# A change to a kernel

A Trainium2 kernel in raw Bass for eight cores. Each change is traced through the code before it is run; then its result is given, and at the end why.

## The inputs

From the reference program:

~~~python
D_MODEL = 2048
BATCH = 4
SEQ = 2048
DEPTH = 1
DEC_BATCH = 128
DEC_SEQ = 1
RWKV_HEADS = 16
HEAD_SIZE = 64
RWKV_WIDTH = RWKV_HEADS * HEAD_SIZE
LORA_RANK = 64
LRU_WIDTH = 1024
LRU_BLOCKS = 16
LRU_BLOCK = LRU_WIDTH // LRU_BLOCKS
CONV_W = 4
LRU_C = 8.0
SHIFT_W = 3 * RWKV_WIDTH + 2 * LORA_RANK
IN_W = SHIFT_W + RWKV_WIDTH + 2 * LRU_WIDTH + 2 * D_MODEL
RMS_EPS = 1e-6
GN_EPS = 1e-5 * HEAD_SIZE
def setup_inputs(seed: int = 0) -> dict:
    key = jax.random.key(seed)
    ks = jax.random.split(key, 32)
    f32 = jnp.float32
    L = DEPTH
    def nrm(k, shape, scale):
        return jax.random.normal(k, shape, f32) * scale
    a_c = jax.random.uniform(ks[26], (L, LRU_WIDTH), f32, minval=0.9, maxval=0.999)
    a_base = a_c ** (1.0 / LRU_C)
    lru_lambda = jnp.log(a_base) - jnp.log1p(-a_base)
    return {
        "x_prompt": nrm(ks[0], (BATCH, SEQ, D_MODEL), 1.0),
        "x_sample": nrm(ks[1], (DEC_BATCH, DEC_SEQ, D_MODEL), 1.0),
        "state_shift": nrm(ks[2], (L, DEC_BATCH, SHIFT_W), 1.0),
        "state_wkv": nrm(ks[3], (L, DEC_BATCH, RWKV_HEADS, HEAD_SIZE, HEAD_SIZE), 0.3),
        "state_conv": nrm(ks[4], (L, DEC_BATCH, CONV_W - 1, LRU_WIDTH), 1.0),
        "state_lru": nrm(ks[5], (L, DEC_BATCH, LRU_WIDTH), 0.5),
        "norm_g": 1.0 + nrm(ks[6], (L, D_MODEL), 0.02),
        "w_in": nrm(ks[7], (L, D_MODEL, IN_W), D_MODEL ** -0.5),
        "rwkv_mu": jax.random.uniform(ks[8], (L, SHIFT_W), f32),
        "w_decay0": jax.random.uniform(ks[9], (L, RWKV_WIDTH), f32, minval=-5.0, maxval=-0.5),
        "w_decay_up": nrm(ks[10], (L, LORA_RANK, RWKV_WIDTH), 0.5 * LORA_RANK ** -0.5),
        "w_iclr0": nrm(ks[11], (L, RWKV_WIDTH), 0.3),
        "w_iclr_up": nrm(ks[12], (L, LORA_RANK, RWKV_WIDTH), LORA_RANK ** -0.5),
        "k_k": 0.85 + nrm(ks[13], (L, RWKV_WIDTH), 0.05),
        "k_a": 1.0 + nrm(ks[14], (L, RWKV_WIDTH), 0.05),
        "r_k": nrm(ks[15], (L, RWKV_HEADS, HEAD_SIZE), 0.1),
        "ln_x_g": 1.0 + nrm(ks[16], (L, RWKV_WIDTH), 0.02),
        "ln_x_b": nrm(ks[17], (L, RWKV_WIDTH), 0.02),
        "w_out_rwkv": nrm(ks[18], (L, RWKV_WIDTH, D_MODEL), RWKV_WIDTH ** -0.5),
        "conv_w": nrm(ks[19], (L, CONV_W, LRU_WIDTH), CONV_W ** -0.5),
        "conv_b": nrm(ks[20], (L, LRU_WIDTH), 0.02),
        "lru_gx_w": nrm(ks[21], (L, LRU_BLOCKS, LRU_BLOCK, LRU_BLOCK), LRU_BLOCK ** -0.5),
        "lru_gx_b": nrm(ks[22], (L, LRU_WIDTH), 0.02),
        "lru_ga_w": nrm(ks[23], (L, LRU_BLOCKS, LRU_BLOCK, LRU_BLOCK), LRU_BLOCK ** -0.5),
        "lru_ga_b": nrm(ks[24], (L, LRU_WIDTH), 0.02),
        "lru_lambda": lru_lambda,
        "w_out_lru": nrm(ks[25], (L, LRU_WIDTH, D_MODEL), LRU_WIDTH ** -0.5),
        "w_out": nrm(ks[27], (L, D_MODEL, D_MODEL), D_MODEL ** -0.5),
        "final_norm_g": 1.0 + nrm(ks[28], (D_MODEL,), 0.02),
    }
~~~

## The kernel

This version passes the check below. Parts that the changes do not touch are left out, as marked.

~~~python
import numpy as np
import concourse.bass as bass
import concourse.mybir as mybir
from concourse.bass_utils import run_bass_kernel_spmd
F32 = mybir.dt.float32
BF16 = mybir.dt.bfloat16
AF = mybir.ActivationFunctionType
ALU = mybir.AluOpType
AX = mybir.AxisListType
NCORES = 8
D = 2048
CW = 1024
INW = 10368
SHW = 3200
PT = 512
NS = 16
NCOL = PT + NS
NCH = 8
G0, MU0, WD0, WI0, KK0, KA0, RK0, LG0, LB0, CW0, CB0, GXB0, GAB0, LAM0, NPV = (
    0, 16, 41, 49, 57, 65, 73, 81, 89, 97, 129, 137, 145, 153, 161)
DSC = 0.6065306597126334
ROWS = [slice(0, 64), slice(64, 128)]
FULL = [False, False, True, True]
SAMP = [False, False, False, True]
RINGS = {"z": [0, 1], "m": [3, 4], "p": [2, 5, 6], "c": [7], "mz": [0, 1, 2], "my": [4, 5, 6], "mzs": [3], "mys": [7]}
NW = 6
NWO = 10
EARLY = 2
TILES = [8, 0, 1, 2, 3, 4, 5, 6, 7]
def unit(n):
    return n // 16 * 2 + n % 2, n % 16 // 2
class Plan:
    def __init__(self):
        self.steps = []
        self.order = {"P": [], "A": [], "D": []}
        self.bank = {}
        self.fills = [0] * 8
        self.turn = dict.fromkeys(RINGS, 0)
        self.blocks = []
        self.block = {}
        self.last = []
        self.num = {}
        self.count = {}
    def fix(self, key, b):
        self.bank.setdefault(key, []).append((b, self.fills[b]))
        self.fills[b] += 1
    def take(self, key, name, n=1):
        for _ in range(n):
            self.fix(key, RINGS[name][self.turn[name] % len(RINGS[name])])
            self.turn[name] += 1
    def use(self, name, where, key):
        if name not in self.block:
            self.block[name] = len(self.blocks)
            self.blocks.append((name, where))
            self.last.append(key)
        self.last[self.block[name]] = key
    def weights(self, st):
        k, p = st[:2]
        if k in COLUMN and st[-1] == 0:
            self.use((k, p // 2) + st[2:-1], COLUMN[k] + (st[3] * 8 if k == "z" else 0) + st[2], st[:-1])
        elif k == "z24":
            self.use((k, p // 2), 24, st)
        elif k == "ez":
            self.use(st[:3], 49 + st[2] * 16 + st[1], st[:3] + (2,))
    def add(self, *st):
        k = st[0]
        self.num[st] = self.count[k] = self.count.get(k, -1) + 1
# ... lines 68 to 80 left out
COLUMN = {"z": 0, "rg": 25, "lz": 33, "lg": 41}
WEIGHT = {"z": 2, "rg": 2, "lz": 2, "lg": 2, "h": 1.5, "g": 1.5, "y": 2, "kks": 2, "bos": 2, "pm": 3, "pv": 3, "lora": 1,
          "sb": 3}
LANES = {"ez": (31.0, 33.0), "xs": (1.0, 13.0), "z0": (-2.0, -1.64), "lora0": (-1.61, -1.561), "kk0": (-1.501, -1.154), "cl0": (-1.354, -1.305), "kkr0": (-1.305, -1.256), "av0": (-1.256, -1.158), "ex0": (-1.158, -1.06), "a0": (-1.0, -0.7), "t0": (-0.7, -0.288), "t40": (-0.288, -0.205), "t50": (-0.205, -0.164), "ta0": (-0.164, -0.081), "pp0": (-0.081, -0.04), "h0": (-0.2, 0.94), "lz0": (-0.23, 0.0), "lc0": (0.34, 0.39), "la0": (0.53, 0.585), "lh0": (0.585, 0.64), "z1": (-2.0, -1.67), "lora1": (-1.55, -1.512), "kk1": (-1.512, -1.399), "cl1": (-1.399, -1.362), "kkr1": (-1.362, -1.324), "av1": (-1.324, -1.248), "bo1": (-1.248, -1.105), "ex1": (-1.135, -1.06), "a1": (-1.03, -0.663), "t1": (-0.663, -0.297), "t41": (-0.297, -0.223), "t51": (-0.223, -0.187), "ta1": (-0.187, -0.113), "pp1": (-0.113, -0.077), "rt1": (-0.077, -0.04), "h1": (-0.2, 0.745), "y1": (0.745, 0.94), "sb1": (1.21, 1.535), "pm1": (1.535, 1.596), "rg1": (1.596, 1.758), "pv1": (1.758, 1.819), "pn1": (1.839, 1.88), "lg1": (0.6, 0.87), "lz1": (-0.23, 0.0), "lc1": (0.34, 0.45), "la1": (0.53, 0.585), "lh1": (0.585, 0.64), "lb0": (0.17, 0.17), "lb1": (0.17, 0.17)}
def lane(steps, name, n):
    first, last = LANES[name + str(unit(n)[0] // 2)]
    w = [0 if st[0] in ("sh", "rs", "lc", "lo") else WEIGHT.get(st[0], 1) for st in steps]
    out, done, mid = [], 0, first
    for st, v in zip(steps, w):
        mid = first + (last - first) * (done + v / 2) / max(sum(w), 1) if v else mid
        out.append((n + mid, st))
        done += v
    return out
def quarters(*key):
    return [key + (q,) for q in range(4)]
def unit_steps(n):
    p, hp = unit(n)
# ... lines 98 to 109 left out
    parts = {
        "z": z, "lora": [("lora", p, hp)], "kk": [("kk", p, hp), ("kks", p, hp)], "cl": [("cl", p, hp)],
        "kkr": [("kkr", p, hp)], "av": [("av", p, hp), ("km", p, hp)], "ex": [("ex", p, hp), ("b2", p, hp)], "a": a, "t": t,
        "t4": [("ly", p, hp, 4), ("lx", p, hp, 4, 0)], "t5": [("lx", p, hp, 5, 0)],
        "ta": [("ta", p, hp, 0), ("ta", p, hp, 1)], "pp": [("pp", p, hp)],
        "h": [("h0", p, hp), ("g", p, hp)] + [("h", p, hp, ch) for ch in range(NCH)],
# ... lines 116 to 127 left out
def xstage(p):
    return [("x", p, t) for t in range(4)] + [("xt", p, k) for k in range(16)]
class Work:
    def __init__(self, us, after, banks):
        self.us, self.after, self.banks = us, after, banks
        self.place = self.start = self.end = None
def worklist():
    w = {}
    def op(st, engine, us, *after, banks=()):
        w[st, engine] = Work(us, list(after), list(banks))
    for p in range(4):
        for t in range(5 if p == 3 else 4):
            st = ("x", p, t)
            back = ("x", p, t - 2) if t >= 2 or p in (0, 2) else ("x", p - 1, t + 2)
            if p >= 2:
                back = ("x", p, t - 1) if t else ("x", p - 1, 3)
            op(st, "S", 5, (back, "A"))
            op(st, "A", 4.5, (st, "S"), (("xt", p, 15) if t == 4 else ("xt", p - 1, 15), "P"))
        for k in range(16):
            st = ("xt", p, k)
            op(st, "P", 0.35, (("x", p, 3), "A"), banks=[("p", 1, 1, [(st, "D")])])
            op(st, "D", 0.5, (st, "P"))
        if p == 3:
            op(("xts", 3), "P", 0.8, (("x", 3, 4), "A"), banks=[("p", 1, 1, [(("xts", 3), "D")])])
            op(("xts", 3), "D", 0.5, (("xts", 3), "P"))
        st = ("z24", p)
# ... lines 154 to 162 left out
    for n in range(32):
        p, hp = unit(n)
        full, samp = FULL[p], SAMP[p]
        gs = range(2) if full else range(1)
        def of(k, *rest, back=0):
            return (k,) + (unit(n - back) if n >= back else ("-", n)) + rest
        def projection(k, g, done):
            for q in range(4):
                st = of(k, *g, q)
                banks = []
                if q == 0:
                    banks.append(("z", 1, 1, done[:1]))
                if q == 3 and (samp or k == "z" and g == (0,) and p == 2):
                    banks.append(("m", 1, 1, done[-1:]))
                op(st, "P", 0.9 + 0.6 * len(banks) * (q == 3), (of(k, *g, q - 1), "P"), (("z24", p), "P"), banks=banks)
        def pe(st, us, engine, us2, *after, ring="p", n=1, more=(), times=1):
            op(st, "P", us, *after, banks=[(ring, n, times, [(st, engine)])])
            op(st, engine, us2, (st, "P"), *more)
# ... lines 181 to 186 left out
            op(st, "A", 1.0 if samp else 0.69, (of("z", g, 3), "P"), done, (of("b2", back=1), "A"))
            op(st, "D", 1.1 + 0.4 * samp + 0.45 * (full and g == 2), (st, "A"), *([(of("tk", 1, back=2), "P")] if g == 2 else []))
        st = of("lora")
        op(st, "P", 0.8 if samp else 0.6, (("zl", p), "A"), banks=[("m", 2, 1 + samp, [(st, "A")])])
        op(st, "A", 2.0 if samp else 1.4, (st, "P"), done, (of("b2", back=1), "A"))
        op(of("kk"), "A", 0.74, (of("sh", 1), "D"), done, (of("b2", back=1), "A"))
        pe(of("kks"), 1.9, "D", 0.8, (of("kk"), "A"), ring="m", n=1 + samp)
# ... lines 194 to 202 left out
        op(of("ex"), "A", 1.3, (of("cl"), "D"), done)
        op(of("b2"), "A", 1.4 if samp else 0.2, (of("ex"), "A"), (of("km"), "D"), (of("sh", 2), "D"), (of("h", 7, back=3), "D"))
        op(of("b2"), "D", 2.1 if full else 1.4, (of("ex"), "A"), (of("km"), "D"), (of("rt", back=2), "D"), (of("tk", 1, back=2), "P"),
           (of("tk", 0, back=2), "P"), (of("am", 0, 1, back=2), "P"), (of("am", 0, 0, back=2), "P"))
        free = (of("ta", 1, back=1), "P")
        for x in (1, 0):
            for g in gs:
# ... lines 210 to 241 left out
        st = of("lc")
# ... lines 243 to 277 left out
    before = ("b2", 3, 7)
    for st in gate_steps():
        key = st[:4]
        done = [(key + (3,) if len(st) == 5 else st, "A")]
        banks = [] if st[-1] and len(st) == 5 else [("z" if len(st) == 5 else "m", 1, 1, done)]
# ... lines 283 to 285 left out
        before = st
    return w
def gate_steps():
    return [("ez", j, i) + x for j in range(EARLY) for i in range(2)
            for x in [(h, q) for h in range(2) for q in range(4)] + [(2,)]]
AHEAD, HOP = 0.3, 0.15
def planned():
    plan = Plan()
    z0 = LANES["z0"][0]
    rows = [(-9 + i / 32, st) for i, st in enumerate(xstage(0) + [("z24", 0), ("zl", 0)])]
    rows += [(z0 + i / 32, st) for i, st in enumerate(xstage(1) + [("z24", 1), ("zl", 1)] + [("st", i) for i in range(5)])]
    xs = xstage(2) + xstage(3) + [("x", 3, 4), ("xts", 3)]
    rows += [(LANES["xs"][0] + (LANES["xs"][1] - LANES["xs"][0]) * i / len(xs), st) for i, st in enumerate(xs)]
    rows += [(13.6, ("z24", 2)), (13.6, ("zl", 2)), (13.9, ("z24", 3)), (13.9, ("zl", 3))]
# ... lines 300 to 303 left out
    work = worklist()
    waiting = {e: {} for e in "PADGS"}
    begun = {}
    for place, st in sorted(rows, key=lambda row: row[0]):
        plan.num[st] = plan.count[st[0]] = plan.count.get(st[0], -1) + 1
        begun[st] = None
        for e in "PADGS":
            if (st, e) in work:
                x = work[st, e]
                x.place, x.step = place, st
                x.after = [work[a] for a in x.after if a in work]
                waiting[e].setdefault(st[0], []).append(x)
    for x in work.values():
        x.banks = [(ring, n, times, [work[e] for e in empty]) for ring, n, times, empty in x.banks]
    free = dict.fromkeys("PADGS", 0.0)
    held = {}
    def empty(ring, now):
        return [b for b in RINGS[ring] if all(e.end is not None and e.end + HOP <= now for e in held.get(b, ()))]
    now = 0.0
    while any(waiting.values()):
        front = min(q[0].place for kinds in waiting.values() for q in kinds.values())
        idle = True
        for e, kinds in waiting.items():
            if free[e] > now:
                continue
# ... lines 329 to 387 left out
def build():
    nc = bass.Bass("TRN2", target_bir_lowering=False)
    plan = planned()
    pe, act, dve, pool, sp = nc.tensor, nc.scalar, nc.vector, nc.gpsimd, nc.sync
    def din(name, shape):
        return nc.dram_tensor(name, shape, F32, kind="ExternalInput").ap()
    def dout(name, shape):
        return nc.dram_tensor(name, shape, F32, kind="ExternalOutput").ap()
# ... lines 396 to 422 left out
    xrows = [xprev_d[0:512, :], xprev_d[512:1024, :], xown_d[0:512, :], xown_d[512:1024, :]]
    def sb(name, shape, dt):
        return nc.sbuf_tensor("s_" + name, shape, dt).__enter__()
    pb = [nc.psum_tensor("pb%d" % i, [128, 512], F32).__enter__() for i in range(8)]
    ident_f = sb("ident_f", [128, 128], F32)
    ident_b = sb("ident_b", [128, 128], BF16)
# ... lines 429 to 434 left out
    one = sb("one", [128, 1], F32)
# ... lines 436 to 443 left out
    lora_w = sb("lora_w", [128, CW], BF16)
    GXW = sb("GXW", [128, 8, 64], BF16)
    GAW = sb("GAW", [128, 8, 64], BF16)
# ... lines 447 to 457 left out
    rstd = sb("rstd", [128, 8], F32)
# ... lines 459 to 463 left out
    SA = sb("SA", [128, NS], F32)
    hlast = sb("hlast", [128, 16, 1], BF16)
    LW = sb("LW", [128, 2 * PT + NS], BF16)
    hTB = sb("hTB", [128, 16, 2 * PT + NS], BF16)
    HA = sb("HA", [128, 16, 2 * PT + NS], BF16)
    hTA = HA
    ORT, OGT = HA[:, 0:8, :], HA[:, 8:16, :]
    HT = [hTA, hTB]
    WB = [sb("WB%d" % i, [128, 16, 128], BF16) for i in range(NW)]
    AN = 25344
    ARENA = sb("ARENA", [128, AN], F32)
    at = [0]
    def carve(nbytes, dt=F32):
        o = at[0]
        at[0] += nbytes // 4
        assert at[0] <= AN, at[0]
        x = ARENA[:, o:o + nbytes // 4]
        return x if dt == F32 else x.bitcast(BF16)
    def blocks(nbytes, *shape):
        x = carve(nbytes, BF16)
        if len(shape) == 2:
            return x.rearrange("p (c l) -> p c l", l=shape[1])
        return x.rearrange("p (w c l) -> p w c l", c=shape[1], l=shape[2])
    xn = carve(4 * D * 2, BF16).rearrange("p (t d) -> p t d", t=4)
    XT0 = carve(D * 4)
    end = at[0]
    at[0] = 0
# ... lines 491 to 493 left out
    DG = carve(NS * 64 * 2, BF16)
    BONb = [carve(NCOL * 2, BF16) for _ in range(4)]
    RTP = [blocks(1024, NCH, 64) for _ in range(2)]
    assert at[0] <= end
    at[0] = end
    Rt, Kt, Vt, CL, AI, KM, T2, T1 = [carve(NCOL * 4) for _ in range(8)]
    RKV = [Rt, Kt, Vt]
# ... lines 501 to 504 left out
    XT1 = ARENA[:, lru0:lru0 + D]
    XS = carve(NS * 4)
    XCB = carve(NCOL * 2, BF16)
    ARP = [blocks(2048, NCH, 128) for _ in range(2)]
    KTP, BTP, VBP = [[blocks(1024, NCH, 64) for _ in range(2)] for _ in range(3)]
    states = at[0]
    TOKP = [blocks(3072, 3, NCH, 64) for _ in range(2)]
    AW = blocks(2048, 2, NCH, 64)
    MSKP = [blocks(2048, 2, NCH, 64) for _ in range(2)]
    MSBP = [blocks(2048, 2, NCH, 64) for _ in range(2)]
    XQ = [blocks(2048, 2, NCH, 64) for _ in range(2)]
    YL = [blocks(1024, NCH, 64) for _ in range(2)]
    TAUP = [blocks(2048, 2, NCH, 64) for _ in range(2)]
    PTP = [blocks(1024, NCH, 64) for _ in range(2)]
    HBP = [blocks((NCH + 1) * 128, NCH + 1, 64) for _ in range(2)]
    HD = [carve(64 * 4) for _ in range(2)]
    STIN = [ARENA[0:NS, states + o:states + o + w] for o, w in ((0, SHW), (SHW, 3072), (SHW + 3072, 1024))]
    at[0] = 0
    WOUT = [carve(D * 2, BF16) for _ in range(6)]
    assert at[0] == end
    GT = [[[carve(PT * 4) for _ in range(2)] + [carve(NS * 4)] for _ in range(2)] for _ in range(EARLY)]
    assert at[0] <= elem
    MT = carve(16 * (2 * PT + NS) * 2, BF16).rearrange("p (j c) -> p j c", j=16)
    WOB = [[blocks(2048, 8, 128) for _ in range(2)] for _ in range(2)]
    STG = [carve(PT * 4), LW[:].bitcast(F32)[:, 0:PT]]
    JUNK = [WOB[q // 2][q % 2].rearrange("p a b -> p (a b)").bitcast(F32) for q in range(4)]
    WOUT += [carve(D * 2, BF16) for _ in range(NWO - 6)]
    hflat = hTB[:].rearrange("p a b -> p (a b)").bitcast(F32)
    OUTB = [hflat[:, i * D:(i + 1) * D] for i in range(3)]
    FG = hflat[:, 3 * D:4 * D]
    def pv(off, i):
        return pvec[:, off + i:off + i + 1]
    def c3(t):
        return t[:, 0:PT].rearrange("p (c l) -> p c l", l=64)
    sems = {}
    def s(name):
        if name not in sems:
            sems[name] = nc.alloc_semaphore(name=name)
        return sems[name]
    def room(key, i=0):
        b, u = plan.bank[key][i]
        return s("done%d" % b), u
    def fill(key, i=0):
        return s("full%d" % plan.bank[key][i][0])
    def filled(key, i=0):
        b, u = plan.bank[key][i]
        return s("full%d" % b), u + 1
    def empty(key, i=0):
        return s("done%d" % plan.bank[key][i][0])
    def emptied(key, i=0):
        b, u = plan.bank[key][i]
        return s("done%d" % b), u + 1
    def num(*st):
        return plan.num[st]
    def ps(key, i=0):
        return pb[plan.bank[key][i][0]]
    def nu(p, hp):
        return p // 2 * 16 + hp * 2 + p % 2
    def fu(p, hp):
        return nu(p, hp) - 16
    def before(p, hp, k):
        return unit(nu(p, hp) - k)
    def ocols(p):
        return slice(p % 2 * PT, p % 2 * PT + width(p))
    def parts(p):
        return [slice(0, PT), slice(PT, NCOL)] if SAMP[p] else [slice(0, PT)]
    def width(p):
        return NCOL if SAMP[p] else PT
    def plan_am(p, hp, x):
        return [("am", p, hp, x, g) for g in (range(2) if FULL[p] else range(1))]
    def wslot(k):
        return WB[k % NW]
    def cols(p):
        return slice(p % 2 * PT, p % 2 * PT + PT)
    def program_pool():
# ... lines 580 to 583 left out
        def load(k):
            if k >= NW:
                pool.wait_ge(*filled(plan.last[k - NW], -1))
            if k < len(plan.blocks):
                where = w_in[plan.blocks[k][1]]
            else:
                where = wout_d[NWO + k - len(plan.blocks)]
            pool.dma_start(out=wslot(k)[:].rearrange("p a b -> p (a b)"), in_=where).then_inc(s("wb%d" % (k % NW)), 16)
        def load_branches(j):
            for i in range(2):
                if j >= 2:
                    pool.wait_ge(*filled(("my", j - 2, i), -1))
                pool.dma_start(out=WOB[j % 2][i].rearrange("p a b -> p (a b)"), in_=(worw_d, wolru_d)[i][j]).then_inc(
                    s("ab%d%d" % (j % 2, i)), 16)
            if 2 <= j < 2 + NWO:
                pool.dma_start(out=WOUT[j - 2], in_=wout_d[j - 2]).then_inc(s("ld_wo"), 16)
        for k in range(4):
            load(k)
        pool.dma_start(out=lora_w[0:64, :], in_=wdu_d[:, :]).then_inc(s("ld_lw"), 16)
        pool.dma_start(out=lora_w[64:128, :], in_=wiu_d[:, :]).then_inc(s("ld_lw2"), 16)
        for h2 in range(2):
            o = slice(h2 * 64, (h2 + 1) * 64)
            pool.dma_start(out=GXW[o, :, :], in_=gxw_d.rearrange("(hb h2) i j -> h2 i hb j", h2=2)[h2]).then_inc(s("ld_gx%d" % h2), 16)
            pool.dma_start(out=GAW[o, :, :], in_=gaw_d.rearrange("(hb h2) i j -> h2 i hb j", h2=2)[h2]).then_inc(s("ld_ga%d" % h2), 16)
        pool.memset(mask2[:], 1.0).then_inc(s("pset"), 1)
        pool.memset(maskY[:], 1.0).then_inc(s("pset"), 1)
        pool.wait_ge(s("pset"), 3)
# ... lines 611 to 614 left out
        pool.affine_select(out=maskY[0:64, :], in_=maskY[0:64, :], pattern=[[-1, 64]], compare_op=ALU.is_gt, fill=0.0,
                           base=0, channel_multiplier=1).then_inc(s("pset"), 1)
        pool.wait_ge(s("pset"), 4)
        pool.dma_start(out=mask2[64:128, :, :], in_=mask2[0:64, :, :]).then_inc(s("masks"), 16)
        pool.dma_start(out=maskY[64:128, :], in_=maskY[0:64, :]).then_inc(s("masksY"), 16)
        for k in range(4, NW):
            load(k)
        after = {}
        for k in range(NW, len(plan.blocks) + 16 - NWO):
            key = plan.last[k - NW]
            after.setdefault(key + (3,) if key[0] in ("z", "rg", "lz", "lg") else key, []).append(k)
        for st in plan.steps:
# ... lines 627 to 643 left out
            elif k == "fence":
                pool.wait_ge(s("fence"), 3)
                load_branches(0)
                load_branches(1)
            elif k == "my" and st[2] == 1 and st[1] < 14:
                load_branches(st[1] + 2)
    xload, used = {}, [0, 0]
    for st in plan.steps:
        if st[0] == "x":
            b = st[2] % 2 if st[1] < 2 else 0
            xload[st] = (b, used[b])
            used[b] += 1
    STP = [(0, 0, 16), (0, 16, 9), (1, 0, 16), (1, 16, 8), (2, 0, 8)]
    OT = [[(shcP[0][:], 25), (hcar[:], 8)], [(convc[:, q, :], 8) for q in range(3)]]
    OT += [[(Hf[:, hp, :], 64) for hp in range(g, g + 4)] for g in (0, 4)]
    for src, nblk in ((shiftOutT, 25), (hlruT, 8), (convT[:, :, 0, :], 8)):
        OT += [[(src[:, q, :], NS) for q in range(g, min(g + 4, nblk))] for g in range(0, nblk, 4)]
    def ot_dst(i):
        if i < 11:
            g = (i - 4) * 512
            return o_shs[:, g:min(g + 512, SHW)]
        g = (i - 11) % 2 * 512
        return o_lrus[:, g:g + 512] if i < 13 else o_convs[:, 2, g:g + 512]
# ... lines 667 to 670 left out
    def out_load(i):
        t = TILES[i]
        if t < 8:
            sp.dma_start(out=OUTB[i % 3], in_=xrows[2 + t // 4][t % 4 * 128:(t % 4 + 1) * 128, :]).then_inc(
                s("ld_ob%d" % (i % 3)), 16)
        else:
            sp.dma_start(out=OUTB[i % 3][0:NS, :], in_=xs_d[:, :]).then_inc(s("ld_ob%d" % (i % 3)), 16)
    def program_sp():
        sp.dma_start(out=pvec[:], in_=pvec_d[:, :]).then_inc(s("ld_pvec"), 16)
        sp.dma_start(out=flag[:], in_=flag_d[:, :]).then_inc(s("ld_flag"), 16)
        for st in plan.steps:
            k = st[0]
            p = st[1] if len(st) > 1 else 0
            if k == "x":
                t = st[2]
                b, c = xload[st]
                if p < 2:
                    if c:
                        sp.wait_ge(s("xn"), num("x", p, t) - 1)
                elif num("x", p, t) == 8:
                    sp.wait_ge(s("xn"), 7)
                else:
                    sp.wait_ge(s("xn"), num("x", p, t))
                if t < 4:
                    sp.dma_start(out=(XT0, XT1)[b], in_=xrows[p][t * 128:(t + 1) * 128, :]).then_inc(s("ld_x%d" % b), 16)
                else:
                    sp.dma_start(out=XT0[0:NS, :], in_=xs_d[:, :]).then_inc(s("ld_x0"), 16)
                if p == 0 and t == 3:
                    sp.dma_start(out=STIN[0], in_=sshift_d[:, :]).then_inc(s("ld_st0"), 16)
                    sp.dma_start(out=STIN[1], in_=sconv_d.rearrange("s j c -> s (j c)")).then_inc(s("ld_st1"), 16)
                    sp.dma_start(out=STIN[2], in_=slru_d[:, :]).then_inc(s("ld_st2"), 16)
            elif k == "sb" and st[3] == 0:
                hp = st[2]
# ... lines 704 to 752 left out
        sp.dma_start(out=o_convs[:, 0:2, :], in_=sconv_d[:, 1:3, :]).then_inc(s("o_small"), 16)
# ... lines 754 to 759 left out
    def program_pe():
        def ready(name):
            kb = plan.block[name]
            pe.wait_ge(s("wb%d" % (kb % NW)), 16 * (kb // NW + 1))
            return wslot(kb)
        def samples(key, i, wt, rhs, kcs=16):
            pe.wait_ge(*room(key, i))
            for kc in range(kcs):
                x = pe.matmul(ps(key, i)[:, 0:NS], lhsT=wt[:, kc, :], rhs=rhs[:, kc, 2 * PT:2 * PT + NS], start=(kc == 0),
                              stop=(kc == kcs - 1))
            x.then_inc(fill(key, i), 1)
        def head_sums(key, p, src, mat):
            for i, c in enumerate(parts(p)):
                pe.wait_ge(*room(key, i))
                pe.matmul(ps(key, i)[:, 0:c.stop - c.start], lhsT=mat[:], rhs=src[:, c], start=True,
                          stop=True).then_inc(fill(key, i), 1)
        def both(n=NCH, first=0):
            return [(ch, ROWS[h2]) for ch in range(first, first + n) for h2 in range(2)]
        pe.wait_ge(s("setup"), 1)
        for st in plan.order["P"]:
# ... lines 780 to 784 left out
            AR, KT, BT, VB, TOK, MSK, MSB, TAU, PT_, RT, HB = [x[u] for x in (
# ... lines 786 to 789 left out
            elif k == "xt":
                kk = st[2]
                if kk == 0:
                    pe.wait_ge(s("xn"), num("x", p, 3) + 1)
                pe.wait_ge(*room(st))
                pv_ = ps(st)[:].bitcast(BF16)
                for t in range(4):
                    i = pe.transpose(pv_[:, t * 128:(t + 1) * 128], xn[:, t, kk * 128:(kk + 1) * 128], ident_b[:])
                i.then_inc(fill(st), 1)
            elif k == "xts":
                pe.wait_ge(s("xn"), 17)
                pe.wait_ge(*room(st))
                pv_ = ps(st)[:].bitcast(BF16)
                for kk in range(16):
# ... lines 804 to 846 left out
            elif k == "lora":
                hp = st[2]
                pe.wait_ge(s("lwt"), p + 1)
                if n == 0:
                    pe.wait_ge(s("ld_lw"), 16)
                    pe.wait_ge(s("ld_lw2"), 16)
                m = 0
                for r in ROWS:
                    for c in [cols(p)] + ([slice(2 * PT, 2 * PT + NS)] if SAMP[p] else []):
                        pe.wait_ge(*room(st, m))
                        pe.matmul(ps(st, m)[:, 0:c.stop - c.start], lhsT=lora_w[r, hp * 128:(hp + 1) * 128],
                                  rhs=LW[r, c], start=True, stop=True).then_inc(fill(st, m), 1)
                        m += 1
            elif k == "kks":
                pe.wait_ge(s("sq"), n + 1)
                head_sums(st, p, T2, onesblk)
# ... lines 863 to 1086 left out
    def program_act():
# ... lines 1088 to 1092 left out
        for st in plan.order["A"]:
# ... lines 1094 to 1101 left out
            elif k == "x":
                t, xi = st[2], num(*st)
                b, before_ = xload[st]
                m, dst, c = (128, xn[:, t, :], xi % 8) if t < 4 else (NS, xn[:, 0, :], 0)
                src = (XT0, XT1)[b]
                act.wait_ge(s("ld_x%d" % b), 16 * (before_ + 1))
                if t == 4:
                    act.wait_ge(*filled(("xt", p, 15)))
                elif p:
                    act.wait_ge(*filled(("xt", p - 1, 15)))
                act.activation(out=dst[0:m, :], in_=src[0:m, :], func=AF.Square,
                               accum_out=ssq[0:m, c:c + 1]).then_inc(s("xs"), 1)
                act.wait_ge(s("xs"), xi + 1)
                act.activation(out=tq1[0:m, c:c + 1], in_=ssq[0:m, c:c + 1], func=AF.Ln, scale=1.0 / D,
                               bias=xeps[0:m, 0:1]).then_inc(s("xl"), 1)
                act.wait_ge(s("xl"), xi + 1)
                act.activation(out=rstd[0:m, c:c + 1], in_=tq1[0:m, c:c + 1], func=AF.Exp, scale=-0.5).then_inc(s("xr"), 1)
                act.wait_ge(s("xr"), xi + 1)
                act.activation(out=dst[0:m, :], in_=src[0:m, :], func=AF.Identity,
                               scale=rstd[0:m, c:c + 1]).then_inc(s("xn"), 1)
            elif k in ("z24", "sh"):
                blk = 24 if k == "z24" else st[3] * 8 + st[2]
                key = st if k == "z24" else ("z",) + st[1:]
                dst = T1 if k == "z24" else RKV[st[3]]
                if k == "sh" and n:
                    act.wait_ge(s("b2d"), n)
                    if samp and st[2]:
                        act.wait_ge(s("smp"), st[2])
                if k == "z24" and p >= 2:
                    act.wait_ge(*filled(("lora", p - 2, 7), -1))
                if samp:
                    act.wait_ge(*filled(key, 1))
# ... lines 1134 to 1137 left out
                act.activation(out=dst[:, 0:PT], in_=ps(key)[:, 0:PT], func=AF.Identity,
                               scale=omu[:, blk:blk + 1]).then_inc(s("zc24" if k == "z24" else "zc"), 1)
            elif k == "zl":
                act.wait_ge(s("shd24"), p + 1)
                c = slice(cols(p).start, cols(p).start + ncol)
                act.activation(out=LW[0:64, c], in_=T1[0:64, 0:ncol], func=AF.Tanh)
                act.copy(out=LW[64:128, c], in_=T1[64:128, 0:ncol]).then_inc(s("lwt"), 1)
            elif k == "lora":
                hp = st[2]
                i = 0
                for dst, off in ((CL, WD0), (AI, WI0)):
                    for c in parts(p):
                        act.wait_ge(*filled(st, i))
                        if i == 0 and n:
                            act.wait_ge(s("b2d"), n)
                            if samp and hp:
                                act.wait_ge(s("smp"), hp)
                        act.activation(out=dst[:, c], in_=ps(st, i)[:, 0:c.stop - c.start], func=AF.Sigmoid,
                                       bias=pv(off, hp)).then_inc(empty(st, i), 1)
                        i += 1
            elif k == "kk":
                hp = st[2]
                act.wait_ge(s("shd"), num("sh", p, hp, 1) + 1)
                act.activation(out=T2[:, 0:ncol], in_=Kt[:, 0:ncol], func=AF.Square, scale=pv(KK0, hp)).then_inc(
                    s("sq"), 1)
            elif k == "kkr":
# ... lines 1164 to 1179 left out
            elif k == "b2":
# ... lines 1181 to 1185 left out
                if samp:
                    SMP = SMP2[:, hp % 3]
# ... lines 1188 to 1357 left out
    def program_dve():
# ... lines 1359 to 1394 left out
        for st in plan.order["D"]:
# ... lines 1396 to 1400 left out
            AR, MSK, MSB, HB = ARP[u], MSKP[u], MSBP[u], HBP[u]
# ... lines 1402 to 1412 left out
                else:
                    dve.tensor_copy(out=(shiftT if which == 0 else hlruT)[:, g0:g0 + m, :],
                                    in_=ps(st)[:, 0:m * NS].rearrange("p (a s) -> p a s", s=NS)).then_inc(empty(st), 1)
            elif k == "xt":
                dve.wait_ge(*filled(st))
                dve.tensor_scalar(out=HT[p // 2][:, st[2], cols(p)], in0=ps(st)[:].bitcast(BF16)[:, 0:PT],
                                  scalar1=pv(G0, st[2]), scalar2=None, op0=ALU.mult).then_inc(empty(st), 1)
                if p == 1 and st[2] == 15:
                    for kk in range(13, 16):
                        dve.wait_ge(*emptied(("xt", p, kk)))
                    dve.tensor_copy(out=hlast[:], in_=hTA[:, :, 2 * PT - 1:2 * PT]).then_inc(s("hlast"), 1)
            elif k == "xts":
# ... lines 1425 to 1434 left out
            elif k in ("z24", "sh"):
# ... lines 1436 to 1443 left out
                if k == "sh" and st[3] == 2:
                    VB = VBP[u].rearrange("p c l -> p (c l)")
# ... lines 1446 to 1504 left out
            elif k == "b2":
                hp = st[2]
                dve.wait_ge(s("ep"), n + 1)
                dve.wait_ge(s("bv"), n + 1)
                dve.wait_ge(s("km"), n + 1)
                dve.tensor_tensor(out=AR[:, :, 0:64], in0=c3(T2), in1=EPt[:, :, 0:64], op=ALU.mult)
                if full:
                    dve.tensor_tensor(out=AR[:, :, 64:128], in0=c3(Rt), in1=EPt[:, :, 1:65], op=ALU.mult)
                dve.wait_ge(s("ex"), n + 1)
                dve.tensor_tensor(out=BTP[u], in0=c3(AI), in1=c3(CL), op=ALU.mult)
                dve.tensor_tensor(out=KTP[u], in0=c3(KM), in1=c3(CL), op=ALU.mult).then_inc(s("b2d"), 1)
            elif k == "am":
                x, g = st[3:]
# ... lines 1518 to 1581 left out
            elif k == "sb":
                hp, i5 = st[2:]
                SMP = SMP2[:, hp % 3]
# ... lines 1585 to 1763 left out
_CACHE = {}
def _pvec(inp):
    def colz(v):
        v = np.asarray(v, np.float32).reshape(-1)
        return v.reshape(-1, 128).T
    parts = [colz(inp["norm_g"][0]), colz(inp["rwkv_mu"][0]), colz(inp["w_decay0"][0]), colz(inp["w_iclr0"][0]),
             colz(inp["k_k"][0]), colz(inp["k_a"][0]), colz(inp["r_k"][0]), colz(inp["ln_x_g"][0]),
             colz(inp["ln_x_b"][0]), colz(inp["conv_w"][0]), colz(inp["conv_b"][0]), colz(inp["lru_gx_b"][0]),
             colz(inp["lru_ga_b"][0]), colz(inp["lru_lambda"][0])]
    pv = np.ascontiguousarray(np.concatenate(parts, axis=1), dtype=np.float32)
    assert pv.shape == (128, NPV), pv.shape
    return pv
def _blocks(w, rows, cols):
    w = np.asarray(w, np.float32)
    a, b = w.shape[0] // (rows * 128), w.shape[1] // cols
    w = w.reshape(a, rows, 128, b, cols).transpose(0, 3, 2, 1, 4)
    return np.ascontiguousarray(w.reshape(a, b, 128, rows * cols))
def kernel(**inp):
# ... lines 1782 to 1808 left out
    R = res.results
# ... lines 1810 to 1823 left out
~~~

## The check

Each version is built for the chip and then run in the instruction-level simulator with its race detector on. The run must end, and the outputs must be finite and agree with the reference within bounds. A version can fail by a data race, a semaphore race, a deadlock, NaN or inf, wrong values, a read of memory that it has not written, or a refusal by the build. The simulator fills memory that was never written with NaN and refuses most reads of bytes that still belong to an earlier tile.

## Change 1, to the kernel above

~~~diff
--- before.py
+++ after.py
@@ -138,15 +138,18 @@
     for p in range(4):
         for t in range(5 if p == 3 else 4):
             st = ("x", p, t)
-            back = ("x", p, t - 2) if t >= 2 or p in (0, 2) else ("x", p - 1, t + 2)
-            if p >= 2:
-                back = ("x", p, t - 1) if t else ("x", p - 1, 3)
-            op(st, "S", 5, (back, "A"))
+            if p < 2:
+                op(st, "S", 4.5, (("x", p - 1, t), "D"))
+                op(st, "A", 2.9, (st, "S"))
+                op(st, "D", 2.2, (st, "A"))
+                continue
+            back = ("x", p, t - 1) if t else ("x", p - 1, 3)
+            op(st, "S", 5, (back, "D" if p == 2 and t == 0 else "A"))
             op(st, "A", 4.5, (st, "S"), (("xt", p, 15) if t == 4 else ("xt", p - 1, 15), "P"))
         for k in range(16):
             st = ("xt", p, k)
-            op(st, "P", 0.35, (("x", p, 3), "A"), banks=[("p", 1, 1, [(st, "D")])])
-            op(st, "D", 0.5, (st, "P"))
+            op(st, "P", 0.35, (("x", p, 3), "A" if p >= 2 else "D"), banks=[("p", 1, 1, [(st, "D")])])
+            op(st, "D", 0.5, (st, "P"), *([(("st", i), "D") for i in range(5)] if p == 2 and k == 0 else []))
         if p == 3:
             op(("xts", 3), "P", 0.8, (("x", 3, 4), "A"), banks=[("p", 1, 1, [(("xts", 3), "D")])])
             op(("xts", 3), "D", 0.5, (("xts", 3), "P"))
@@ -187,7 +190,8 @@
             op(st, "A", 1.0 if samp else 0.69, (of("z", g, 3), "P"), done, (of("b2", back=1), "A"))
             op(st, "D", 1.1 + 0.4 * samp + 0.45 * (full and g == 2), (st, "A"), *([(of("tk", 1, back=2), "P")] if g == 2 else []))
         st = of("lora")
-        op(st, "P", 0.8 if samp else 0.6, (("zl", p), "A"), banks=[("m", 2, 1 + samp, [(st, "A")])])
+        op(st, "P", 0.8 if samp else 0.6, (("zl", p), "A"), banks=[("m", 2, 1, [(st, "A")])] + (
+            [("p", 1, 1, [(st, "A")])] if samp else []))
         op(st, "A", 2.0 if samp else 1.4, (st, "P"), done, (of("b2", back=1), "A"))
         op(of("kk"), "A", 0.74, (of("sh", 1), "D"), done, (of("b2", back=1), "A"))
         pe(of("kks"), 1.9, "D", 0.8, (of("kk"), "A"), ring="m", n=1 + samp)
@@ -203,6 +207,7 @@
         op(of("ex"), "A", 1.3, (of("cl"), "D"), done)
         op(of("b2"), "A", 1.4 if samp else 0.2, (of("ex"), "A"), (of("km"), "D"), (of("sh", 2), "D"), (of("h", 7, back=3), "D"))
         op(of("b2"), "D", 2.1 if full else 1.4, (of("ex"), "A"), (of("km"), "D"), (of("rt", back=2), "D"), (of("tk", 1, back=2), "P"),
+           *([(("xt", 1, 15), "P"), (("x", 1, 3), "D")] if n == 0 else []),
            (of("tk", 0, back=2), "P"), (of("am", 0, 1, back=2), "P"), (of("am", 0, 0, back=2), "P"))
         free = (of("ta", 1, back=1), "P")
         for x in (1, 0):
@@ -293,7 +298,8 @@
     plan = Plan()
     z0 = LANES["z0"][0]
     rows = [(-9 + i / 32, st) for i, st in enumerate(xstage(0) + [("z24", 0), ("zl", 0)])]
-    rows += [(z0 + i / 32, st) for i, st in enumerate(xstage(1) + [("z24", 1), ("zl", 1)] + [("st", i) for i in range(5)])]
+    rows += [(-8.9 + t / 32, ("x", 1, t)) for t in range(4)]
+    rows += [(z0 + i / 32, st) for i, st in enumerate(xstage(1)[4:] + [("z24", 1), ("zl", 1)] + [("st", i) for i in range(5)])]
     xs = xstage(2) + xstage(3) + [("x", 3, 4), ("xts", 3)]
     rows += [(LANES["xs"][0] + (LANES["xs"][1] - LANES["xs"][0]) * i / len(xs), st) for i, st in enumerate(xs)]
     rows += [(13.6, ("z24", 2)), (13.6, ("zl", 2)), (13.9, ("z24", 3)), (13.9, ("zl", 3))]
@@ -321,7 +327,7 @@
         return [b for b in RINGS[ring] if all(e.end is not None and e.end + HOP <= now for e in held.get(b, ()))]
     now = 0.0
     while any(waiting.values()):
-        front = min(q[0].place for kinds in waiting.values() for q in kinds.values())
+        front = min([q[0].place for kinds in waiting.values() for k, q in kinds.items() if k != "x"])
         idle = True
         for e, kinds in waiting.items():
             if free[e] > now:
@@ -505,6 +511,7 @@
     XT1 = ARENA[:, lru0:lru0 + D]
     XS = carve(NS * 4)
     XCB = carve(NCOL * 2, BF16)
+    early = at[0]
     ARP = [blocks(2048, NCH, 128) for _ in range(2)]
     KTP, BTP, VBP = [[blocks(1024, NCH, 64) for _ in range(2)] for _ in range(3)]
     states = at[0]
@@ -518,7 +525,8 @@
     PTP = [blocks(1024, NCH, 64) for _ in range(2)]
     HBP = [blocks((NCH + 1) * 128, NCH + 1, 64) for _ in range(2)]
     HD = [carve(64 * 4) for _ in range(2)]
-    STIN = [ARENA[0:NS, states + o:states + o + w] for o, w in ((0, SHW), (SHW, 3072), (SHW + 3072, 1024))]
+    XT2, XT3 = [ARENA[:, o:o + D] for o in (states + 2 * D, early)]
+    xn1 = ARENA[:, states:states + 2 * D].bitcast(BF16).rearrange("p (t d) -> p t d", t=4)
     at[0] = 0
     WOUT = [carve(D * 2, BF16) for _ in range(6)]
     assert at[0] == end
@@ -532,6 +540,7 @@
     hflat = hTB[:].rearrange("p a b -> p (a b)").bitcast(F32)
     OUTB = [hflat[:, i * D:(i + 1) * D] for i in range(3)]
     FG = hflat[:, 3 * D:4 * D]
+    STIN = [hflat[0:NS, o:o + w] for o, w in ((0, SHW), (SHW, 3072), (SHW + 3072, 1024))]
     def pv(off, i):
         return pvec[:, off + i:off + i + 1]
     def c3(t):
@@ -597,7 +606,7 @@
                     s("ab%d%d" % (j % 2, i)), 16)
             if 2 <= j < 2 + NWO:
                 pool.dma_start(out=WOUT[j - 2], in_=wout_d[j - 2]).then_inc(s("ld_wo"), 16)
-        for k in range(4):
+        for k in range(2):
             load(k)
         pool.dma_start(out=lora_w[0:64, :], in_=wdu_d[:, :]).then_inc(s("ld_lw"), 16)
         pool.dma_start(out=lora_w[64:128, :], in_=wiu_d[:, :]).then_inc(s("ld_lw2"), 16)
@@ -617,7 +626,8 @@
         pool.wait_ge(s("pset"), 4)
         pool.dma_start(out=mask2[64:128, :, :], in_=mask2[0:64, :, :]).then_inc(s("masks"), 16)
         pool.dma_start(out=maskY[64:128, :], in_=maskY[0:64, :]).then_inc(s("masksY"), 16)
-        for k in range(4, NW):
+        for k in range(2, NW):
+            pool.wait_ge(s("ld_x%d" % ((k - 1) % 4)), 16 * ((k - 1) // 4 + 1))
             load(k)
         after = {}
         for k in range(NW, len(plan.blocks) + 16 - NWO):
@@ -647,10 +657,10 @@
                 load_branches(1)
             elif k == "my" and st[2] == 1 and st[1] < 14:
                 load_branches(st[1] + 2)
-    xload, used = {}, [0, 0]
+    xload, used = {}, [0] * 4
     for st in plan.steps:
         if st[0] == "x":
-            b = st[2] % 2 if st[1] < 2 else 0
+            b = st[2] if st[1] < 2 else 0
             xload[st] = (b, used[b])
             used[b] += 1
     STP = [(0, 0, 16), (0, 16, 9), (1, 0, 16), (1, 16, 8), (2, 0, 8)]
@@ -686,16 +696,14 @@
                 b, c = xload[st]
                 if p < 2:
                     if c:
-                        sp.wait_ge(s("xn"), num("x", p, t) - 1)
-                elif num("x", p, t) == 8:
-                    sp.wait_ge(s("xn"), 7)
+                        sp.wait_ge(s("xn"), num("x", p, t) - 3)
                 else:
                     sp.wait_ge(s("xn"), num("x", p, t))
                 if t < 4:
-                    sp.dma_start(out=(XT0, XT1)[b], in_=xrows[p][t * 128:(t + 1) * 128, :]).then_inc(s("ld_x%d" % b), 16)
+                    sp.dma_start(out=(XT0, XT1, XT2, XT3)[b], in_=xrows[p][t * 128:(t + 1) * 128, :]).then_inc(s("ld_x%d" % b), 16)
                 else:
                     sp.dma_start(out=XT0[0:NS, :], in_=xs_d[:, :]).then_inc(s("ld_x0"), 16)
-                if p == 0 and t == 3:
+                if p == 1 and t == 3:
                     sp.dma_start(out=STIN[0], in_=sshift_d[:, :]).then_inc(s("ld_st0"), 16)
                     sp.dma_start(out=STIN[1], in_=sconv_d.rearrange("s j c -> s (j c)")).then_inc(s("ld_st1"), 16)
                     sp.dma_start(out=STIN[2], in_=slru_d[:, :]).then_inc(s("ld_st2"), 16)
@@ -794,7 +802,8 @@
                 pe.wait_ge(*room(st))
                 pv_ = ps(st)[:].bitcast(BF16)
                 for t in range(4):
-                    i = pe.transpose(pv_[:, t * 128:(t + 1) * 128], xn[:, t, kk * 128:(kk + 1) * 128], ident_b[:])
+                    x = xn1 if p == 1 else xn
+                    i = pe.transpose(pv_[:, t * 128:(t + 1) * 128], x[:, t, kk * 128:(kk + 1) * 128], ident_b[:])
                 i.then_inc(fill(st), 1)
             elif k == "xts":
                 pe.wait_ge(s("xn"), 17)
@@ -850,13 +859,16 @@
                 if n == 0:
                     pe.wait_ge(s("ld_lw"), 16)
                     pe.wait_ge(s("ld_lw2"), 16)
-                m = 0
-                for r in ROWS:
-                    for c in [cols(p)] + ([slice(2 * PT, 2 * PT + NS)] if SAMP[p] else []):
-                        pe.wait_ge(*room(st, m))
-                        pe.matmul(ps(st, m)[:, 0:c.stop - c.start], lhsT=lora_w[r, hp * 128:(hp + 1) * 128],
-                                  rhs=LW[r, c], start=True, stop=True).then_inc(fill(st, m), 1)
-                        m += 1
+                for m, r in enumerate(ROWS):
+                    pe.wait_ge(*room(st, m))
+                    pe.matmul(ps(st, m)[:, 0:PT], lhsT=lora_w[r, hp * 128:(hp + 1) * 128], rhs=LW[r, cols(p)], start=True,
+                              stop=True).then_inc(fill(st, m), 1)
+                if SAMP[p]:
+                    pe.wait_ge(*room(st, 2))
+                    for m, r in enumerate(ROWS):
+                        i = pe.matmul(ps(st, 2)[:, m * NS:(m + 1) * NS], lhsT=lora_w[r, hp * 128:(hp + 1) * 128],
+                                      rhs=LW[r, 2 * PT:2 * PT + NS], start=True, stop=True)
+                    i.then_inc(fill(st, 2), 1)
             elif k == "kks":
                 pe.wait_ge(s("sq"), n + 1)
                 head_sums(st, p, T2, onesblk)
@@ -1102,12 +1114,12 @@
             elif k == "x":
                 t, xi = st[2], num(*st)
                 b, before_ = xload[st]
-                m, dst, c = (128, xn[:, t, :], xi % 8) if t < 4 else (NS, xn[:, 0, :], 0)
-                src = (XT0, XT1)[b]
+                m, dst, c = (128, (xn1 if p == 1 else xn)[:, t, :], xi % 8) if t < 4 else (NS, xn[:, 0, :], 0)
+                src = (XT0, XT1, XT2, XT3)[b]
                 act.wait_ge(s("ld_x%d" % b), 16 * (before_ + 1))
                 if t == 4:
                     act.wait_ge(*filled(("xt", p, 15)))
-                elif p:
+                elif p >= 2:
                     act.wait_ge(*filled(("xt", p - 1, 15)))
                 act.activation(out=dst[0:m, :], in_=src[0:m, :], func=AF.Square,
                                accum_out=ssq[0:m, c:c + 1]).then_inc(s("xs"), 1)
@@ -1116,9 +1128,10 @@
                                bias=xeps[0:m, 0:1]).then_inc(s("xl"), 1)
                 act.wait_ge(s("xl"), xi + 1)
                 act.activation(out=rstd[0:m, c:c + 1], in_=tq1[0:m, c:c + 1], func=AF.Exp, scale=-0.5).then_inc(s("xr"), 1)
-                act.wait_ge(s("xr"), xi + 1)
-                act.activation(out=dst[0:m, :], in_=src[0:m, :], func=AF.Identity,
-                               scale=rstd[0:m, c:c + 1]).then_inc(s("xn"), 1)
+                if p >= 2:
+                    act.wait_ge(s("xr"), xi + 1)
+                    act.activation(out=dst[0:m, :], in_=src[0:m, :], func=AF.Identity,
+                                   scale=rstd[0:m, c:c + 1]).then_inc(s("xn"), 1)
             elif k in ("z24", "sh"):
                 blk = 24 if k == "z24" else st[3] * 8 + st[2]
                 key = st if k == "z24" else ("z",) + st[1:]
@@ -1127,6 +1140,8 @@
                     act.wait_ge(s("b2d"), n)
                     if samp and st[2]:
                         act.wait_ge(s("smp"), st[2])
+                if k == "z24" and p:
+                    act.wait_ge(s("lwt"), p)
                 if k == "z24" and p >= 2:
                     act.wait_ge(*filled(("lora", p - 2, 7), -1))
                 if samp:
@@ -1144,17 +1159,20 @@
                 act.copy(out=LW[64:128, c], in_=T1[64:128, 0:ncol]).then_inc(s("lwt"), 1)
             elif k == "lora":
                 hp = st[2]
-                i = 0
-                for dst, off in ((CL, WD0), (AI, WI0)):
-                    for c in parts(p):
-                        act.wait_ge(*filled(st, i))
-                        if i == 0 and n:
-                            act.wait_ge(s("b2d"), n)
-                            if samp and hp:
-                                act.wait_ge(s("smp"), hp)
-                        act.activation(out=dst[:, c], in_=ps(st, i)[:, 0:c.stop - c.start], func=AF.Sigmoid,
-                                       bias=pv(off, hp)).then_inc(empty(st, i), 1)
-                        i += 1
+                if n:
+                    act.wait_ge(s("b2d"), n)
+                    if samp and hp:
+                        act.wait_ge(s("smp"), hp)
+                for i, (dst, off) in enumerate(((CL, WD0), (AI, WI0))):
+                    act.wait_ge(*filled(st, i))
+                    act.activation(out=dst[:, 0:PT], in_=ps(st, i)[:, 0:PT], func=AF.Sigmoid, bias=pv(off, hp)).then_inc(
+                        empty(st, i), 1)
+                if samp:
+                    act.wait_ge(*filled(st, 2))
+                    for i, (dst, off) in enumerate(((CL, WD0), (AI, WI0))):
+                        x = act.activation(out=dst[:, PT:NCOL], in_=ps(st, 2)[:, i * NS:(i + 1) * NS], func=AF.Sigmoid,
+                                           bias=pv(off, hp))
+                    x.then_inc(empty(st, 2), 1)
             elif k == "kk":
                 hp = st[2]
                 act.wait_ge(s("shd"), num("sh", p, hp, 1) + 1)
@@ -1413,8 +1431,16 @@
                 else:
                     dve.tensor_copy(out=(shiftT if which == 0 else hlruT)[:, g0:g0 + m, :],
                                     in_=ps(st)[:, 0:m * NS].rearrange("p (a s) -> p a s", s=NS)).then_inc(empty(st), 1)
+            elif k == "x" and p < 2:
+                t, xi = st[2], num(*st)
+                dve.wait_ge(s("xr"), xi + 1)
+                dve.tensor_scalar(out=(xn, xn1)[p][:, t, :], in0=(XT0, XT1, XT2, XT3)[t], scalar1=rstd[:, xi:xi + 1],
+                                  scalar2=None, op0=ALU.mult).then_inc(s("xn"), 1)
             elif k == "xt":
                 dve.wait_ge(*filled(st))
+                if p == 2 and st[2] == 0:
+                    for i in range(5):
+                        dve.wait_ge(*emptied(("st", i)))
                 dve.tensor_scalar(out=HT[p // 2][:, st[2], cols(p)], in0=ps(st)[:].bitcast(BF16)[:, 0:PT],
                                   scalar1=pv(G0, st[2]), scalar2=None, op0=ALU.mult).then_inc(empty(st), 1)
                 if p == 1 and st[2] == 15:
@@ -1507,6 +1533,9 @@
                 dve.wait_ge(s("ep"), n + 1)
                 dve.wait_ge(s("bv"), n + 1)
                 dve.wait_ge(s("km"), n + 1)
+                if n == 0:
+                    dve.wait_ge(s("xn"), 8)
+                    dve.wait_ge(*filled(("xt", 1, 15)))
                 dve.tensor_tensor(out=AR[:, :, 0:64], in0=c3(T2), in1=EPt[:, :, 0:64], op=ALU.mult)
                 if full:
                     dve.tensor_tensor(out=AR[:, :, 64:128], in0=c3(Rt), in1=EPt[:, :, 1:65], op=ALU.mult)
~~~

### Trace

1. Hunks in order.
 - `worklist` x/xt: x for p<2 becomes S, A, D; `xt` follows D for p<2; `xt(2,0)` on D follows the five `st`.
 - lora banks: m×2, plus p×1 for sample units.
 - `b2` D at n=0 follows `xt(1,15)` P and `x(1,3)` D.
 - rows: `x(1,t)` moves to -8.9; `front` skips x.
 - Arena: `early`, XT2, XT3, xn1 are new views; STIN moves to `hflat`.
 - Pool: weight loads 2..5 wait on `ld_x*`.
 - SP: four x buffers, new `xn` thresholds, STIN loads at p=1, t=3.
 - PE: xn1 in `xt`; lora sample matmuls share one bank.
 - ACT: Identity dropped for p<2; z24 waits `lwt`; lora reordered.
 - DVE: new x branch, `st` wait, b2 wait.

2. Arena words. xn is 4096 and XT0 2048, so `end`=6144. From `early`: ARP 1024, KTP 512, BTP 512, VBP 512, so `states`=early+2560. XT3 = early..early+2048 covers exactly ARP, KTP and BTP, and not VBP. xn1 = states..+4096 covers TOKP 1536, AW 512, MSKP 1024, MSBP 1024. XT2 = states+4096..+6144 covers XQ 1024, YL 512 and TAUP[0] 512. HBP starts at states+7168, clear of all of these. The last carve ends at states+7872, unchanged by the diff. All three views stay below it. Lines 501 to 504 hold lru0 and are left out, so the gap between XT1 and `early` cannot be formed.

3. Can unit 0 overwrite these views too early? `sh` with g=2 writes VBP, which is outside. The first printed write to ARP/KTP/BTP is `b2` on DVE, and at n=0 it now waits `dve.wait_ge(s("xn"), 8)` and `dve.wait_ge(*filled(("xt", 1, 15)))`. The first covers XT1 to XT3 (DVE reads them; the ACT Square reads precede `xr`). The second covers PE's last read of xn1. Steps that need b2's output come after `b2d`, hence after both. The writers of TOKP and beyond are in unprinted lines; worklist lets b2 wait on `tk` and `am` of unit n-2, consistent with those steps reading b2's output.

4. Does the DVE self-wait on `xn` deadlock? It needs x(1,0..3) earlier in DVE order. The modelled edge `(("x", 1, 3), "D")` forces that, and the x queue is first in, first out. The `xt(1,15)` edge does the same for PE. Its p-ring banks need earlier DVE `xt` emptying, which the bank model carries. No cycle there.

5. x numbering. Row places: x(0,3) at -9+3/32 = -8.906, x(1,0) at -8.9, so nums are 0..3 and 4..7. For p=1, SP waits `num-3` = t+1: DVE has finished x(0,t), and ACT finished earlier, before reload of buffer t. x(2,0), num 8, waits 8; x(3,0) waits 12; x(3,4) waits 16. `xload`: buffer 0 has use counts 0, 1, then 2 for x(2,0), so ACT waits `ld_x0` ≥ 48. No two loads on one semaphore overlap, because each reload follows consumption of the previous one.

6. `xn` now has two incrementers. DVE makes 1..8. ACT's first increment follows `ld_x0` ≥ 48, whose DMA SP issued after `xn` ≥ 8. So the values are ordered and no wait can be met by a stranger.

7. DVE x: reads XT[t] fp32, scalar `rstd[:, xi:xi+1]` with xi 0..7 in an 8-column tile, writes bf16. It waits `xr` ≥ xi+1, after ACT's Square wrote the same xn slice and ACT waited on `xs`. Could rstd column 0 be rewritten by x(2,0) first? That comes after `xn` ≥ 8, so every DVE read is done. The operands are legal SBUF ones. ACT's dropped `xt(0,15)` wait for p=1 guarded xn, which p=1 no longer writes; p=2 waits `xt(1,15)`, later on PE than `xt(0,15)`.

8. STIN in `hflat`: 3200+3072+1024 = 7296 of 8448 words, partitions 0..15. The next printed writer of hTB is DVE `xt(2,k)`; at k=0 it waits `emptied(("st", i))` for all five, each after the PE read filled its bank. Those increments are DVE's own in the printed copy, and the added worklist edge places them earlier. OUTB and FG come at the tail.

9. Pool. k=2 waits `ld_x1`≥16, k=3 `ld_x2`≥16, k=4 `ld_x3`≥16, k=5 `ld_x0`≥32. The last needs x(1,0), which needs only `xn`≥1, that is DVE's x(0,0). No weight block lies on that path, and the masks are issued before the waits.

10. z24 on ACT waits `lwt` ≥ p, raised by ACT's own `zl(p-1)`. Does zl(p-1) come first? For p=1, zl(0) has place about -8.3 and z24(1) about z0+16/32 = -1.5, behind sixteen `xt` steps. For p=3, zl(2) is at 13.6 and z24(3) at 13.9. The z24 work entries are left out (154 to 162). In the old code z24(3) ahead of zl(2) would already overwrite T1, so an edge there is likely but unseen.

11. Lora sample bank: indices are 0 and 1 on m, 2 on p. `filled(("lora", p-2, 7), -1)` is for p-2 in {0,1}, index 1, still the last. PE writes columns 0:16 then 16:32 with `start=True` both. The Trainium skill states that `first_mm` clears bits over the bank and leaves data, and neither group accumulates further, so values survive. ACT reads after the second matmul's fill; PE matmuls complete in program order.

12. Those two matmuls use rows 0:64 and 64:128 and one bank. The Trainium skill warns that writes from different row tiles into one bank × quadrant can collide on the chip. Here they are back to back with no wait between them and write all quadrants. The columns are disjoint, so no byte is written twice; a detector that tracks overlapping bytes sees nothing, while one that models row tiles would report a bank conflict. This stays open, and is the sharpest doubt.

13. The first DVE readers of CL and AI after lora are in left-out lines. The index meaning changed for sample units (1 was CL's sample part, now AI). A reader waiting on index -1 is covered by `x.then_inc(empty(st, 2), 1)`, after both sample activations; a reader on another index cannot be judged.

14. XT1 overlays LRU buffers and is now last read by DVE rather than ACT. Writers there start with `lz` near -0.23, far behind `xt(1,k)` near -2, whose PE wait on `xn` ≥ 8 precedes later PE fills. The exact PE order is the planner's, but the gap is wide.

15. `front` with x excluded: its list is empty only if nothing but x waits, and x ends well before the gate steps.

16. Weighing: buffer lifetimes, thresholds and modelled edges agree wherever printed. The riskiest new access is b2's write over XT3 at n=0, closed by `dve.wait_ge(s("xn"), 8)`. What remains is the row-tile bank share of step 12, then the unseen index users of step 13. No certain fault follows from the printed lines, so the forecast is a pass, with a bank conflict as the likeliest failure.

Verdict before the run: it passes the check (chance of passing: 66 in 100).

### Result

The version failed with a data race.

~~~text
PsumBankConflict: PSUM bank conflict (core 0): PE WRITE(pb6) and the earlier PE WRITE(pb6) both use PSUM bank 6, partitions 0-31, and nothing orders them: the earlier instruction is PE instruction #9088 and engine PE is only synchronized with PE instructions through #9047. PSUM collision: two Tensor Engine matmuls from different row tiles (stationary operands at SBUF partitions 0 and 64, tiling mode 64x128) write the same PSUM bank quadrant (partitions 0-127 and 0-127) without ordering. The PE array runs different row tiles of one tiling mode concurrently; on trn2 this is NRT error 1004 (PSUM_COLLISION) at 4 or more fp32 columns per matmul and silently wrong sums at 1-2 columns.
Prior Instruction I-11500 :  PE Matmult out=[dt.float32@pb6_set:[[512, 128], [1, 16]]] in=[dt.bfloat16@s_LW_set+1024:[[1040, 64], [1, 16]], dt.bfloat16@s_lora_w_set:[[1024, 64], [1, 128]]] start_tensor_calc=True stop_tensor_calc=True tile_size=(64, 128) tile_position=(0, 0) 
Current Instruction I-11501 :  PE Matmult out=[dt.float32@pb6_set+16:[[512, 128], [1, 16]]] in=[dt.bfloat16@s_LW_set+67584:[[1040, 64], [1, 16]], dt.bfloat16@s_lora_w_set+65536:[[1024, 64], [1, 128]]] start_tensor_calc=True stop_tensor_calc=True tile_size=(64, 128) tile_position=(64, 0)  update:S[full6]++1
~~~

## Trying a fix

Step 12 found this fault: I-11500 (earlier, PE #9088; stationary partition 0, columns 0:16) and I-11501 (partition 64, columns 16:32) are lora's two sample matmuls into pb6. PE is synchronized only through #9047, so the second needs a wait on the first's completion.

~~~diff
--- before.py
+++ after.py
@@ -867,7 +867,9 @@
                     pe.wait_ge(*room(st, 2))
                     for m, r in enumerate(ROWS):
+                        if m:
+                            pe.wait_ge(s("lorarow"), hp + 1)
                         i = pe.matmul(ps(st, 2)[:, m * NS:(m + 1) * NS], lhsT=lora_w[r, hp * 128:(hp + 1) * 128],
                                       rhs=LW[r, 2 * PT:2 * PT + NS], start=True, stop=True)
-                    i.then_inc(fill(st, 2), 1)
+                        i.then_inc(fill(st, 2) if m else s("lorarow"), 1)
             elif k == "kks":
                 pe.wait_ge(s("sq"), n + 1)
~~~

The first matmul raises "lorarow" on completion and the second waits for it, so the two row tiles never write the bank together. Only p=3 has samples and its hp run 0 to 7 in order, so the count is hp + 1; the bank still gains one fill. The wait needs only an earlier PE instruction, so it cannot deadlock. The new risks are one more semaphore and an unseen reader of CL or AI that waits on a changed bank index. Chance of passing: 82 in 100.

The patched version passed the check.

The run confirms that a wait between the two sample matmuls is enough in the simulator; the patched version was not run on a chip. The patch cures the fault and keeps the shared bank and its one fill. A bank of its own for each row tile's sample columns would also keep the two apart, but would take back the sharing.

## Why change 1 failed

The case is decided by the rule on the Trainium skill's PSUM page: different row tiles may not write one PSUM bank × quadrant at the same time, disjoint columns or not, and software has to order them.

Before the change, each of a sample unit's four `lora` matmuls took its own fill of an m bank and waited for its own `room(st, m)`. A second write to a bank therefore waited until ACT had emptied the first. The new branch has one `room` wait for both sample matmuls.

A chip would fail too: 16 columns per matmul is past the four from which error 1004 is reported.

The trace in hindsight. Step 12 met the exact pair and named the rule. It went wrong in leaving the case open between a detector of overlapping bytes and one that models row tiles: the rule made the code wrong either way, and with no wait between the two matmuls the printed loop alone decided it. Step 16 then called this only a doubt and forecast a pass.

Step 11 concluded "so values survive" from the `first_mm` bits alone, which leaves the collision out. Its "PE matmuls complete in program order" serves ACT's read, but completion order does not stop two row tiles from writing a bank concurrently.

Step 8 miscounts `hflat`: 16 × 1040 bf16 values are 8320 words, not 8448, and the 7296 words of STIN still fit.

Step 13's readers stay unprinted; the patched version keeps the bank indices as the change has them and passed, so the new meaning of index 1 was not a fault.

To carry over. When a change merges several matmuls into one PSUM bank, compare the start partitions of their stationary operands: different row tiles of one tiling mode in one bank × quadrant collide even at disjoint columns, unless something orders them.
